# A change to a kernel

A Trainium2 kernel in raw Bass. Each change is traced through the code before it is run; then its result is given, and at the end why.

## The inputs

From the reference program:

~~~python
D_MODEL = 1024
BATCH = 1
SEQ = 512
DEPTH = 2
DEC_BATCH = 8
DEC_SEQ = 4
PAST_LEN = 256
PAGE_SIZE = 128
N_MIXERS = 2
CONV_EXPAND = 2
D_CONV = CONV_EXPAND * D_MODEL
CONV_WIDTH = 31
CONV_STATE = CONV_WIDTH - 1
N_HEADS = 16
HEAD_DIM = D_MODEL // N_HEADS
N_KV_GROUPS = 4
HEADS_PER_GROUP = N_HEADS // N_KV_GROUPS
D_ATTN = N_HEADS * HEAD_DIM
D_KV = N_KV_GROUPS * HEAD_DIM
CMP_BLOCK = 32
CMP_STRIDE = 16
CMP_HIDDEN = 2 * HEAD_DIM
SEL_BLOCK = 64
N_SELECT = 16
WINDOW = 512
N_BRANCH = 3
N_KV_SLOTS = 6
N_PAGED_SLOTS = 4
Q_BLOCK = 64
NSA_IN = 2 * D_ATTN + N_KV_SLOTS * D_KV + N_BRANCH * N_HEADS
N_CONV_LAYERS = (DEPTH + 1) // 2
N_NSA_LAYERS = DEPTH // 2
NORM_EPS = 1e-6
FORCE_SCORE = 1e4
kernel_name = "conformer_conv_nsa_hybrid_step"
_drawn_inputs = setup_inputs
def setup_inputs(seed: int = 0) -> dict:
    key = jax.random.key(seed)
    ks = jax.random.split(key, 24)
    nrm = lambda k, shape, sc: jax.random.normal(k, shape, jnp.float32) * sc
    n_pages = PAST_LEN // PAGE_SIZE
    n_used = DEC_BATCH * n_pages
    n_pool = (5 * n_used + 3) // 4
    perm = jax.random.permutation(ks[0], n_pool)
    page_table = perm[:n_used].reshape(DEC_BATCH, n_pages).astype(jnp.int32)
    win_keep = min(WINDOW, PAST_LEN)
    return {
        "x_prompt": nrm(ks[1], (BATCH, SEQ, D_MODEL), 1.0),
        "x_sample": nrm(ks[2], (DEC_BATCH, DEC_SEQ, D_MODEL), 1.0),
        "cache_kv": nrm(ks[3], (N_NSA_LAYERS, n_pool, PAGE_SIZE, N_PAGED_SLOTS, N_KV_GROUPS, HEAD_DIM), 1.0),
        "state_kv_win": nrm(ks[4], (N_NSA_LAYERS, DEC_BATCH, win_keep, 2, N_KV_GROUPS, HEAD_DIM), 1.0),
        "state_conv": nrm(ks[5], (N_CONV_LAYERS, DEC_BATCH, CONV_STATE, D_CONV), 0.5),
        "page_table": page_table,
        "norm_g": 1.0 + nrm(ks[6], (DEPTH, D_MODEL), 0.02),
        "final_norm_g": 1.0 + nrm(ks[7], (D_MODEL,), 0.02),
        "conv_w_in": nrm(ks[8], (N_CONV_LAYERS, D_MODEL, 3 * D_CONV), D_MODEL ** -0.5),
        "conv_dw_w": nrm(ks[9], (N_CONV_LAYERS, CONV_WIDTH, D_CONV), CONV_WIDTH ** -0.5),
        "conv_dw_b": nrm(ks[10], (N_CONV_LAYERS, D_CONV), 0.02),
        "conv_ln_g": 1.0 + nrm(ks[11], (N_CONV_LAYERS, D_CONV), 0.02),
        "conv_ln_b": nrm(ks[12], (N_CONV_LAYERS, D_CONV), 0.02),
        "conv_w_out": nrm(ks[13], (N_CONV_LAYERS, D_CONV, D_MODEL), D_CONV ** -0.5),
        "nsa_w_in": nrm(ks[14], (N_NSA_LAYERS, D_MODEL, NSA_IN), D_MODEL ** -0.5),
        "nsa_w_out": nrm(ks[15], (N_NSA_LAYERS, D_ATTN, D_MODEL), D_ATTN ** -0.5),
        "nsa_cmp_pe": nrm(ks[16], (N_NSA_LAYERS, 2, CMP_BLOCK, HEAD_DIM), 0.1),
        "nsa_cmp_w1": nrm(ks[17], (N_NSA_LAYERS, 2, CMP_BLOCK, HEAD_DIM, CMP_HIDDEN), (CMP_BLOCK * HEAD_DIM) ** -0.5),
        "nsa_cmp_w2": nrm(ks[18], (N_NSA_LAYERS, 2, CMP_HIDDEN, HEAD_DIM), CMP_HIDDEN ** -0.5),
    }
def setup_inputs(seed=0):
    import zlib
    import numpy as np
    out = dict(_drawn_inputs(seed))
    spreads = {}
    factors = {'final_norm_g': 2.865,
     'conv_dw_b': 3.995,
     'conv_ln_g': 7.023,
     'conv_ln_b': 8.0,
     'nsa_cmp_pe': 3.658}
    for name, (base, spread) in spreads.items():
        noise = np.random.default_rng([zlib.crc32(name.encode()), seed]).standard_normal(out[name].shape)
        drawn = base * np.exp(spread * noise) if base else spread * noise
        out[name] = jnp.asarray(drawn.astype(out[name].dtype))
    for name, factor in factors.items():
        out[name] = (out[name] * factor).astype(out[name].dtype)
    return out
~~~

## The kernel

This version passes the check below. Parts that the changes do not touch are left out, as marked.

~~~python
import numpy as np
import concourse.bass as bass
from concourse import mybir
from contextlib import ExitStack
F32 = mybir.dt.float32
F32R = mybir.dt.float32r
I32 = mybir.dt.int32
ACT = mybir.ActivationFunctionType
ALU = mybir.AluOpType
AX = mybir.AxisListType
P = 128
D = 1024
KT = D // P
NP_, NS_ = 512, 32
T = NP_ + NS_
TA = 256
TB = T - TA
Q = T // 4
SEQS, STEPS = 8, 4
DC = 2048
CT = DC // P
TAPS = 31
STATE = TAPS - 1
PTAPS = 16
PTAPS_LAST = 24
NSH = 4
NCG = 4
GW = NP_ + PTAPS_LAST - NSH
CSTEPS = TAPS - PTAPS + 2
EPS = 1e-6
HEADS, HD, GROUPS = 16, 64, 4
HPG = HEADS // GROUPS
PAST, PAGE = 256, 128
NPG = PAST // PAGE
SEL = 64
CSTRIDE, CBLK = 16, 32
NCP = (NP_ - CBLK) // CSTRIDE + 1
NCS = (PAST + STEPS - CBLK) // CSTRIDE + 1
NEG = -1e30
FLOOR = -1e28
GL = HEADS * 3
VTOK = 2 * GROUPS * HD + GL
VH = VTOK // 2
FT_KV, FT_Q, FT_Z = 8, 8, 8
FT = FT_KV + FT_Q + FT_Z
NKEY = PAST + NS_
BASE = 16512
def conv_steps_to(c):
    return CSTEPS * (c + 1) - (PTAPS_LAST - PTAPS if isinstance(c, int) and c == CT - 1 else 0)
def reaches(i, n):
    return not isinstance(i, int) or i >= n
SAMPLE_WIN = 8
def sample_unit(v):
    w, br = divmod(v, 2) if v < SAMPLE_WIN else (v - SAMPLE_WIN, 2)
    return w // 2, w % 2, br
def build(nc, io):
    ctx = ExitStack()
    with ctx:
        def at(name, shape, offset, dt=F32):
            return nc.alloc_sbuf_tensor_at(name, shape, dt, offset=offset)
        def sem(name):
            return ctx.enter_context(nc.semaphore(name))
        ROW = T * 4
        o = BASE
        X = at("X", [P, KT, T], o); o += KT * ROW
        SM = o; o += 12288
        HR = o; o += KT * ROW
        W1R = o; o += 16384
        G0 = o; o += 2 * KT * ROW
        G1 = o
        NR = 229344 - 4 * ROW
# ... lines 72 to 77 left out
        SMT = s
# ... lines 79 to 81 left out
        SMX = s
# ... lines 83 to 90 left out
        C = at("C", [P, CT, T], G0)
# ... lines 92 to 96 left out
        VS = at("VS", [P, CT, SEQS, STATE + STEPS], s); s += CT * SEQS * (STATE + STEPS) * 4
        VP = at("VP", [P, 2, STATE + NP_], s); s += 2 * 2176
# ... lines 99 to 103 left out
        G = at("G", [P, NCG, GW], s); s += NCG * GW * 4
# ... lines 105 to 112 left out
        BIAS = s
# ... lines 114 to 118 left out
        WTOK = s
# ... lines 120 to 122 left out
        PCT = at("PCT", [HD, 8, NP_], s); s += KT * VTOK * 4
        KK = at("KK", [P, 2, GROUPS, NP_ // 2], s)
        S = at("S", [P, 4, NP_], s); s += 4 * NP_ * 4
        assert s <= NR - 2048
        cache_cmp = at("cache_cmp", [P, 2, SEQS * GROUPS, P], G1)
        cache_sel = at("cache_sel", [P, SEQS, NPG, 4 * P], G1)
        s = RINGA - 2048
        KTm = at("KTm", [P, 2, 2, T], s); s += 4 * ROW
        V = at("V", [P, 5, VTOK], s); s += 5 * VTOK * 4
        PTR = s
        PT = at("PT", [P, 2, NP_], s); s += 2 * NP_ * 4
        kcs = at("kcs", [P, 2, P], s); s += 2 * P * 4
        kcp = at("kcp", [P, 2, 32], s); s += 2 * 32 * 4
        KN = at("KN", [P, 4, NS_], s); s += 4 * NS_ * 4
        assert s <= VSR
        H2 = at("H2", [P, KT, T], G0 + KT * ROW)
        Hl = at("Hl", [P, KT, T], G0 + KT * ROW, F32R)
        Hlz = at("Hlz", [P, KT, T], G1, F32R)
        ringEl = at("ringEl", [P, 3, KT, P], VSR, F32R)
        ringEh = [at("ringEh0", [P, KT, P], BIAS, F32R), at("ringEh1", [P, KT, P], PTR, F32R)]
        wtokl = at("wtokl", [P, KT, VTOK], WTOK, F32R)
        wtokh = at("wtokh", [P, KT - 1, VTOK], G0, F32R)
        wtokh_last = at("wtokh_last", [P, VTOK], SMT, F32R)
        QT = at("QT", [P, 8, T], G0)
        ZT = at("ZT", [P, 8, T], G0 + KT * ROW)
        WOq = at("WOq", [P, 4, KT, P], G0)
        W1 = at("W1", [P, 2, CBLK // 2, P], W1R)
        cbias = at("cbias", [P, 4, NP_], W1R)
        SX = at("SX", [P, 4, NP_], W1R + 4 * NP_ * 4)
        KS = [at("KS0", [P, GROUPS, NP_], W1R, F32R), at("KS1", [P, GROUPS, NP_], VSR, F32R)]
        KTl = at("KTl", [P, 2, 2, T], RINGA - 2048, F32R)
        QS = [at("QS0", [P, NP_], NR - 2048, F32R), at("QS1", [P, NP_], PTR + NP_ * 4, F32R)]
        PTB = at("PTB", [P, 2, 4, NP_], HR)
        cache_win = at("cache_win", [P, SEQS, 8 * P], HR)
        s = NR
        hp = at("hp", [P, 2, GROUPS, 32], s); s += 2 * GROUPS * 32 * 4
        hs = at("hs", [P, 2, GROUPS, SEQS * 16], s); s += 2 * SEQS * GROUPS * 16 * 4
        sbias = at("sbias", [P, 2, 2, NKEY + P], NR)
        s = SMT
        vcd = at("vcd", [HD, 2, P], s)
        s = SMX
        dist = at("dist", [P, NP_], s); s += NP_ * 4
        qblk = at("qblk", [P, SEQS, 2, 32], s); s += SEQS * 2 * 32 * 4
        slopes = at("slopes", [P, 8, 2], s); s += 64
        pe_in = at("pe_in", [P, 2, CBLK // 2], s); s += 128
        pe_hid = at("pe_hid", [P, 2], s); s += 32
        W2 = at("W2", [P, 2, HD], s); s += 512
        headsel = at("headsel", [P, 2, GL], s); s += 2 * GL * 4
        gates_c = at("gates_c", [P, 4, HEADS], s); s += 4 * HEADS * 4
        gates_sw = at("gates_sw", [P, 4, HEADS * 2], s); s += 4 * HEADS * 8
        gpair = at("gpair", [P, 4, 2, 2], s); s += 64
        nmax = at("nmax", [P, 16], s); s += 64
# ... lines 175 to 181 left out
        one = at("one", [P, 1], s)
        scrap = at("scrap", [P, 2], s + 32); s += 64
        pages = at("pages", [1, SEQS * NPG], s, I32); s += 64
        assert s <= HR, (s, HR)
        OS = at("OS", [P, 4, P], NR - 2048)
        gtmp = at("gtmp", [P, 2, 2, GL], NR - 2048)
        ps = ctx.enter_context(nc.psum_tensor("ps", [P, 8, 512], F32))
        def halves(i):
            return ((ps[:, 2 * i, 0:TA], slice(0, TA)), (ps[:, 2 * i + 1, 0:TB], slice(TA, T)))
        def prompt_of(i):
            return ps[:, 2 * i:2 * i + 2, 0:TA]
        def sample_of(i):
            return ps[:, 2 * i + 1, TA:TB]
        def quarters(ap):
            return ap.rearrange("p (j q) -> p j q", j=4)
# ... lines 197 to 287 left out
        zt_ready = sem("zt_ready")
        cs_done = sem("cs_done")
        cs_step = sem("cs_step")
        cs_exp = sem("cs_exp")
        cs_t = sem("cs_t")
        cs_kept = sem("cs_kept")
        kh_ready = sem("kh_ready")
        kh1_ready = sem("kh1_ready")
        kl_ready = sem("kl_ready")
        qh_set = sem("qh_set")
        ql_set = sem("ql_set")
        pc_set = sem("pc_set")
        bias_set = sem("bias_set")
        qk_done = sem("qk_done")
        sc_ready = sem("sc_ready")
        exp_ready = sem("exp_ready")
        gate_set = sem("gate_set")
        inv_ready = sem("inv_ready")
        p_ready = sem("p_ready")
        t_done = sem("t_done")
        pt_kept = sem("pt_kept")
        pv_done = sem("pv_done")
        ss_done = sem("ss_done")
        ss_ready = sem("ss_ready")
        ss_exp = sem("ss_exp")
# ... lines 313 to 324 left out
        def tok_bank(i):
            return 2 * i if i < 4 else 2
        def weights_at(u):
            return S[:, u % 8] if u % 8 < 4 else SX[:, u % 8 - 4]
        def w_o(n):
            return WOq[:, n] if n < 4 else WOp[:] if n == 5 else ringE[:, 2 if n == 4 else n - 6]
        def split(ap):
            return ap.rearrange("p (b t) -> p b t", b=2)
        block = ctx.enter_context(nc.Block())
        @block.sync
        def _(sp):
# ... lines 336 to 338 left out
            def load_wA(c, par, turn):
                if turn is not None:
                    sp.wait_ge(z_done, c - 1)
                sp.dma_start(ringA[:, par], io["w_a"][c]).then_inc(wA_in[par], 16)
# ... lines 343 to 357 left out
            def spread_taps(c, par, ptaps=PTAPS):
                sp.wait_ge(v_ready, 2 * c + 1)
                if reaches(c, 1):
                    sp.wait_ge(taps_done, c)
                k0, width = TAPS - ptaps, NP_ + ptaps - NSH
                for j in range(NCG):
                    for sh in range(NSH):
                        sp.dma_start(G[32 * sh:32 * sh + 32, j, 0:width],
                                     VP[32 * j:32 * j + 32, par, k0 + sh:k0 + sh + width]).then_inc(g_in, 16)
# ... lines 367 to 398 left out
            def load_cache_cmp(i):
                page = sp.value_load(pages[0:1, i:i + 1], min_val=0, max_val=io["cache_cmp"].shape[0] - 1)
                q, pg = divmod(i, NPG)
                for kv in range(2):
                    sp.dma_start(cache_cmp[:, kv, q::SEQS, pg * SEL:(pg + 1) * SEL],
                                 io["cache_cmp"][bass.ds(page, 1), :, kv].rearrange("o p g t -> (o p) g t")).then_inc(cmp_in, 16)
            for n in range(3, FT):
# ... lines 406 to 412 left out
                if n == FT_KV + 3:
                    sp.wait_ge(kv_kept, FT_KV)
                    sp.wait_ge(v_kept, 5)
                    sp.dma_start(io["kv_cmp"], KK[:]).then_inc(kk_stored, 16)
                    sp.dma_start(io["kv_cmp_s"], KN[:]).then_inc(stored, 16)
                    sp.dma_start(io["k_new"], KTm[:]).then_inc(k_stored, 16)
                    sp.dma_start(io["v_new"][:, 0:4], V[:, 0:4, 0:2 * GROUPS * HD]).then_inc(stored, 16)
                    sp.dma_start(io["v_new"][0:NS_, 4], V[0:NS_, 4, 0:2 * GROUPS * HD]).then_inc(stored, 16)
                    sp.wait_ge(hid_done, 2)
                    sp.dma_start(cbias[:], io["cbias"]).then_inc(cbias_in, 16)
            sp.wait_ge(f_done, FT)
            sp.dma_start(w_o(4), io["w_o"][4]).then_inc(wO_in[4], 16)
            for i in range(SEQS * NPG):
                page = sp.value_load(pages[0:1, i:i + 1], min_val=0, max_val=io["cache_sel"].shape[0] - 1)
                sp.dma_start(cache_sel[:, i // NPG, i % NPG, :],
                             io["cache_sel"][bass.ds(page, 1)].rearrange("o p n -> (o p) n")).then_inc(sel_in, 16)
            sp.dma_start(sbias[:], io["sbias"]).then_inc(sbias_in, 16)
            sp.dma_start(io["win_s"], io["win_state"]).then_inc(stored, 16)
            sp.wait_ge(ql_set, 16)
            for n in range(4):
                sp.dma_start(w_o(n), io["w_o"][n]).then_inc(wO_in[n], 16)
            sp.wait_ge(pc_set, 8)
            sp.dma_start(w_o(5), io["w_o"][5]).then_inc(wO_in[5], 16)
            sp.wait_ge(qk_done, 128)
            for n in range(6, KT):
                sp.dma_start(w_o(n), io["w_o"][n]).then_inc(wO_in[n], 16)
            sp.wait_ge(pv_done, 32)
            sp.dma_start(cache_win[:], io["cache_win"]).then_inc(win_in, 16)
            for k in range(KT):
                sp.wait_ge(y_ready, k + 1)
                sp.dma_start(io["y"][:, k], X[:, k]).then_inc(stored, 16)
            sp.wait_ge(stored, 16 * (4 + KT))
            sp.wait_ge(store_p, 16)
        @block.tensor
        def _(pe):
            def add_up(bank, row, first, last, n=Q):
                for j in range(4):
                    mm = nc.tensor.matmul(ps[32 * j:32 * j + 32, bank, 0:n], ones[:, 0:32], row[:, n * j:n * j + n],
                                          start=first, stop=last)
                return mm
            def spread(bank, row4, n=Q):
                for j in range(4):
                    mm = nc.tensor.matmul(ps[:, bank + j, 0:n], ones[32 * j:32 * j + 1, :], row4[32 * j:32 * j + 1, 0:n],
                                          start=True, stop=True)
                return mm
            pe.wait_ge(ones_set, 1)
# ... lines 459 to 463 left out
            def split_product(dst_of, wh, wl, xh, xl, first, last):
                for w, x, begins, ends in ((wh, xh, first, False), (wh, xl, False, False), (wl, xh, False, last)):
                    for dst, cols in dst_of:
                        mm = nc.tensor.matmul(dst, w, x[:, cols], start=begins, stop=ends)
                return mm
            def project(c, par, j, pair, done):
                pe.wait_ge(wAl_ready, 3 * c + j + 1)
                for k in range(KT):
                    if j == 0 and not reaches(c, 1):
                        pe.wait_ge(h1h_ready, k + 1)
                        pe.wait_ge(h1l_ready, k + 1)
                    mm = split_product(halves(pair), ringAh[:, j, k, :], ringAl[:, par, j, k, :],
                                       Hh[:, k, :], Xl[:, k, :], k == 0, k == KT - 1)
                mm.then_inc(done, 1)
            def add_to_mean(c):
                pe.wait_ge(conv_step, conv_steps_to(c))
                pe.wait_ge(pool_step, 7 * c + 7)
                add_up(7, C[:, c, :], c == 0, c == CT - 1).then_inc(c_summed, 1)
            def add_taps(c, diags):
                pe.wait_ge(diag_ready, c + 1)
                pe.wait_ge(g_in, 16 * NCG * NSH * (c + 1))
                if reaches(c, 1):
                    pe.wait_ge(conv_step, CSTEPS * c)
                for q, d in enumerate(diags):
                    for j in range(NCG):
                        mm = nc.tensor.matmul(ps[32 * j:32 * j + 32, 6], d[:, j, :], G[:, j, NSH * q:NSH * q + NP_],
                                              start=(q == 0), stop=(q == len(diags) - 1))
                mm.then_inc(taps_done, 1)
# ... lines 492 to 519 left out
            def out1(n, k):
                return split_product(halves(1 + (n + 1) % 3), ringCh[n % 3][:, k, :], ringCl[:, n % 3, k, :],
                                     Ch[:, k, :], Cl[:, k, :], k == 0, k == CT - 1)
            def sum_x(k):
                pe.wait_ge(squared, KT + CT + k + 1)
                add_up(0, sq[:, k % 2], k == 0, k == KT - 1).then_inc(sq_summed, 1)
# ... lines 526 to 547 left out
            def f_part(n, k, pair, low):
                return split_product(halves(pair), ringEh[n % 2][:, k, :], ringEl[:, n % 3, k, :],
                                     Hh[:, k, :], low[:, k, :], k == 0, k == KT - 1)
            def f_tile(n, pair, low=Hl):
                pe.wait_ge(wEh_ready, n + 1)
                pe.wait_ge(wEl_ready, n - 1)
                for k in range(KT):
                    mm = f_part(n, k, pair, low)
                mm.then_inc(f_done, 1)
# ... lines 557 to 583 left out
            def gate_rows():
                pe.wait_ge(v_kept, 5)
                pe.wait_ge(small_in, 96)
                for sg in range(2):
                    mm = nc.tensor.matmul(ps[:, 2 + sg, 0:GL], rowsel[:, sg, :], V[0:NS_, 4, 2 * GROUPS * HD:VTOK],
                                          start=True, stop=True)
                mm.then_inc(grow_done, 1)
            pe.wait_ge(w1_in, 32)
            pe.wait_ge(cmp_in, 32 * SEQS * NPG)
            pe.wait_ge(v_kept, 4)
            for kv in range(2):
# ... lines 595 to 642 left out
            def compressed_transpose(t):
                pe.wait_ge(cs_step, 9 * t + 9)
                if t >= 1:
                    pe.wait_ge(cs_kept, t)
                for i in range(8):
                    mm = nc.tensor.transpose(ps[0:HD, 6 + i // 4, P * (i % 4):P * (i % 4) + P],
                                             S[:, t, HD * i:HD * i + HD], ident[:])
                mm.then_inc(cs_t, 1)
            q_or_z(FT_KV + FT_Q)
            pe.wait_ge(q_kept, FT_Q)
            for t in range(4):
                if t >= 1:
                    pe.wait_ge(cs_step, 9 * t - 8)
                for h in range(HEADS):
                    g, j = divmod(h, HPG)
                    rows = slice(HD * (g % 2), HD * (g % 2) + HD)
                    col = P * (g // 2) + 32 * j
                    mm = nc.tensor.matmul(ps[:, 4 + g % 2, col:col + 32], QT[rows, HPG * (g // 2) + j, t * P:(t + 1) * P],
                                          kcp[rows, g // 2, :], start=True, stop=True)
                mm.then_inc(cs_done, 1)
                if t >= 1:
                    q_or_z(FT_KV + FT_Q + 2 * t)
                if t >= 1:
                    compressed_transpose(t - 1)
                q_or_z(FT_KV + FT_Q + 2 * t + 1)
            compressed_transpose(3)
            pe.wait_ge(zt_ready, FT_Z)
            def qk(i, u, gp):
                r, b, t = u // 8, u % 8 // 4, u % 4
                rows, n = slice(HD * r, HD * r + HD), (t + 1) * P
                if u % 8 == 0:
                    pe.wait_ge(ql_set, 2 * i + r + 1)
                if u % 4 == 0 and not reaches(i, 1):
                    pe.wait_ge(kl_ready, 2 * b + 2)
                if u >= 4 or reaches(i, 1):
                    pe.wait_ge(sc_ready, 16 * i + u - 3)
                nc.tensor.matmul(ps[:, u % 4, 0:n], QS[r][:, t * P:(t + 1) * P], KS[b][:, 2 * gp + r, 0:n],
                                 start=True, stop=False)
                nc.tensor.matmul(ps[:, u % 4, 0:n], QS[r][rows, t * P:(t + 1) * P], KTl[rows, b, gp, 0:n],
                                 start=False, stop=True).then_inc(qk_done, 1)
            def transpose(i, u):
                t = u % 4
                pe.wait_ge(p_ready, 16 * i + u + 1)
                if u >= 2 or reaches(i, 1):
                    pe.wait_ge(pt_kept, 16 * i + u - 1)
                for k in range(t + 1):
                    mm = nc.tensor.transpose(ps[:, 4 + u % 2, P * k:P * k + P], weights_at(u)[:, P * k:P * k + P], ident[:])
                mm.then_inc(t_done, 1)
            def pv(i, n, gp):
                r, b, k = n // 8, n % 8 // 4, n % 4
                out = ps[HD * r:HD * r + HD, 6 + r]
                if n % 8 == 0:
                    nc.tensor.matmul(out, vcd[:, gp, HD * r:HD * r + HD], PT[0:HD, 0, :], start=True, stop=False)
                if k == 0:
                    pe.wait_ge(pt_kept, 16 * i + n + 4)
                v = b * GROUPS * HD + (2 * gp + r) * HD
                mm = nc.tensor.matmul(out[:, P * k:NP_], V[:, k, v:v + HD], PTB[:, b, k, P * k:NP_],
                                      start=False, stop=(b == 1 and k == 3))
                if k == 3:
                    mm.then_inc(pv_done, 1)
            def attend(i, gp, last_gp):
                for u in range(16):
                    if u >= 4:
                        transpose(i, u - 4)
                    elif reaches(i, 1):
                        transpose(i - 1, u + 12)
                    if u == 8:
                        if reaches(i, 1):
                            pe.wait_ge(og, 2 * i - 1)
                        else:
                            pe.wait_ge(cs_kept, 4)
                        pe.wait_ge(pc_set, i + 1)
                    elif u == 0 and reaches(i, 2):
                        pe.wait_ge(og, 2 * i - 2)
                    qk(i, u, gp)
                    if u >= 8:
                        pv(i, u - 8, gp)
                    elif reaches(i, 1):
                        pv(i - 1, u + 8, last_gp)
            attend(0, 0, 0)
            attend(1, 0, 0)
            with pe.Fori(2, 4) as i:
                attend(i, 0, 0)
            attend(4, 1, 0)
# ... lines 727 to 734 left out
            pe.wait_ge(qblk_ready, 1)
            pe.wait_ge(sel_in, 16 * SEQS * NPG)
            def sample_scores(v):
                gp, sg, br = sample_unit(v)
# ... lines 739 to 756 left out
            def sample_transpose(v):
                br = sample_unit(v)[2]
                pe.wait_ge(ss_step, 3 * v + 3)
                if v >= 2:
                    pe.wait_ge(ss_pt, v - 1)
                for k in range(1 if br == 0 else 2):
                    mm = nc.tensor.transpose(ps[:, 2 + v % 2, P * k:P * k + P], S[:, v % 4, P * k:P * k + P], ident[:])
                if br:
                    mm = nc.tensor.transpose(ps[0:NS_, 2 + v % 2, PAST:PAST + P], S[:, v % 4, PAST:NKEY], ident[:])
                mm.then_inc(ss_t, 1)
            def sample_pv(v):
# ... lines 768 to 775 left out
                if br == 0:
                    nc.tensor.matmul(out[:, 0:P], vcs[:, gp * P:(gp + 1) * P], PT[:, v % 2, 0:P],
                                     start=True, stop=False).then_inc(ss_pv, 1)
                    return
                vnew = (br - 1) * GROUPS * HD + gp * P
# ... lines 781 to 794 left out
            def out2(n, ks, dst_of):
                for k in ks:
                    for dst, cols in dst_of:
                        mm = nc.tensor.matmul(dst, w_o(n)[:, k, :], ZT[:, k, cols], start=(k == 0), stop=(k == KT - 1))
                return mm
# ... lines 800 to 816 left out
            def sum_out(i):
                pe.wait_ge(squared, 2 * KT + CT + i + 1)
                add_up(7, sq2[:, i % 6], i == 0, i == KT - 1).then_inc(sq_summed, 1)
# ... lines 820 to 846 left out
        def _(act):
# ... lines 848 to 853 left out
            def root(n, cols=Q):
                nc.scalar.activation(scrap[:, 0:1], one[:], ACT.Sqrt)
                act.wait_ge(inv_var, n)
                nc.scalar.activation(rstd4[:, 0:cols], rstd4[:, 0:cols], ACT.Sqrt).then_inc(rstd_kept, 1)
            root(1)
            def high_wA(par, j):
                nc.scalar.activation(ringAh[:, j], ringA[:, par, j], ACT.Copy).then_inc(wAh_ready, 1)
# ... lines 861 to 905 left out
            def high_wC(n):
                if n >= 3:
                    act.wait_ge(out1_done, n - 2)
                act.wait_ge(wC_in[n % 3], 16 * (n // 3 + 1))
                nc.scalar.activation(ringCh[n % 3][:], ringC[:, n % 3], ACT.Copy).then_inc(wCh_ready, 1)
# ... lines 911 to 918 left out
            def square_x(k):
                act.wait_ge(x_added, k + 1)
                act.wait_ge(sq_summed, KT + CT + k - 1)
                nc.scalar.activation(sq[:, k % 2, :], X[:, k, :], ACT.Square).then_inc(squared, 1)
            def high_wE(n):
                if n >= FT:
                    return
                act.wait_ge(wE_in[n % 3], 16 * (n // 3 + 1))
                if n >= 2:
                    act.wait_ge(f_done, n - 1)
                nc.scalar.activation(ringEh[n % 2][:], ringE[:, n % 3], ACT.Copy).then_inc(wEh_ready, 1)
# ... lines 930 to 977 left out
            def z_tile(i):
                act.wait_ge(f_done, FT_KV + FT_Q + i + 1)
                nc.scalar.activation(split(ZT[:, i, 0:NP_]), prompt_of(i % 2), ACT.Silu)
                nc.scalar.activation(ZT[:, i, NP_:T], sample_of(i % 2), ACT.Silu).then_inc(zt_ready, 1)
            def keep_compressed(t):
                act.wait_ge(cs_t, t + 1)
                nc.scalar.activation(PCT[:, :, P * t:P * t + P].rearrange("p (a j) q -> p a j q", a=2),
                                     ps[0:HD, 6:8, :].rearrange("p a (j q) -> p a j q", j=4), ACT.Copy).then_inc(cs_kept, 1)
            for t in range(4):
# ... lines 987 to 993 left out
                if t == 3:
                    act.wait_ge(cs_step, 9 * 3 + 1)
                    for r in range(2):
                        for half in range(2):
                            nc.scalar.activation(KS[0][HD * half:HD * half + HD, r::2, :],
                                                 KTm[HD * r:HD * r + HD, 0, :, 0:NP_], ACT.Copy).then_inc(kh_ready, 1)
                z_tile(2 * t + 1)
            keep_compressed(3)
            def exp(i, u):
                n = (u % 4 + 1) * P
                act.wait_ge(sc_ready, 16 * i + u + 1)
                w = weights_at(u)[:, 0:n]
                nc.scalar.activation(w, w, ACT.Exp, scale=-1.0, bias=nmax[:, u:u + 1],
                                     accum_out=rsum[:, u:u + 1]).then_inc(exp_ready, 1)
            def copy_weights(i, u):
                turn, t = u // 4 % 2, u % 4
                act.wait_ge(t_done, 16 * i + u + 1)
                if t == 0 and (u >= 8 or reaches(i, 1)):
                    act.wait_ge(pv_done, 4 * i + u // 4 - 1)
                nc.scalar.activation(PTB[:, turn, 0:t + 1, P * t:P * t + P],
                                     ps[:, 4 + u % 2, 0:(t + 1) * P].rearrange("p (k q) -> p k q", q=P),
                                     ACT.Copy).then_inc(pt_kept, 1)
            def attend(i):
                for u in range(16):
                    if u >= 4:
                        copy_weights(i, u - 4)
                    elif reaches(i, 1):
                        copy_weights(i - 1, u + 12)
                    exp(i, u)
# ... lines 1023 to 1027 left out
            def square_out(i, n):
                if i >= 6:
                    act.wait_ge(sq_summed, 2 * KT + CT + i - 5)
                nc.scalar.activation(sq2[:, i % 6], X[:, n, :], ACT.Square).then_inc(squared, 1)
# ... lines 1032 to 1047 left out
        def _(dve):
# ... lines 1049 to 1051 left out
            def inverse_variance(n, bank, count, done, cols=Q):
                dve.wait_ge(sq_summed, done)
                nc.vector.tensor_scalar(rstd4[:, 0:cols], ps[:, bank, 0:cols], 1.0 / count, EPS,
                                        ALU.mult, ALU.add).then_inc(mean_sq, 1)
                dve.wait_ge(mean_sq, n)
                nc.vector.reciprocal(rstd4[:, 0:cols], rstd4[:, 0:cols]).then_inc(inv_var, 1)
            def normalized(dst, src, gain, factor):
                return nc.vector.scalar_tensor_tensor(quarters(dst), quarters(src), gain, factor, ALU.mult, ALU.mult)
            def low_h1(k):
                dve.wait_ge(h1h_ready, k + 1)
                nc.vector.tensor_tensor(Xl[:, k, :], X[:, k, :], Hh[:, k, :].bitcast(F32), ALU.subtract).then_inc(h1l_ready, 1)
            inverse_variance(1, 7, D, KT)
            dve.wait_ge(rstd_ready, 1)
# ... lines 1065 to 1116 left out
            for c in range(CT):
                nc.vector.tensor_tensor(quarters(C[:, c, :]), quarters(C[:, c, :]), ps[:, 4:8, 0:Q],
                                        ALU.subtract).then_inc(centered, 1)
            inverse_variance(2, 0, DC, KT + CT)
            dve.wait_ge(rstd_ready, 2)
            dve.wait_ge(squared, KT + CT)
            def scale(c):
                nc.vector.tensor_tensor(quarters(C[:, c, :]), quarters(C[:, c, :]), ps[:, 0:4, 0:Q],
                                        ALU.mult).then_inc(scaled, 1)
            for c in range(CT + 4):
                if c < CT:
                    scale(c)
                if c >= 4:
                    dve.wait_ge(ch_ready, c - 3)
                    nc.vector.tensor_tensor(Cl[:, c - 4, :], C[:, c - 4, :], Ch[:, c - 4, :].bitcast(F32),
                                            ALU.subtract).then_inc(cl_ready, 1)
            def low_wC(n):
                dve.wait_ge(wCh_ready, n + 1)
                nc.vector.tensor_tensor(ringCl[:, n % 3], ringC[:, n % 3], ringCh[n % 3][:].bitcast(F32),
                                        ALU.subtract).then_inc(wCl_ready, 1)
            low_wC(2)
            for n in range(KT):
# ... lines 1139 to 1150 left out
            def low_wE(n):
                if n >= FT:
                    return
                dve.wait_ge(wEh_ready, n + 1)
                nc.vector.tensor_tensor(ringEl[:, n % 3], ringE[:, n % 3], ringEh[n % 2][:].bitcast(F32),
                                        ALU.subtract).then_inc(wEl_ready, 1)
            def low_h(k):
                dve.wait_ge(hh_ready, k + 1)
                nc.vector.tensor_tensor(Hl[:, k, :], H2[:, k, :], Hh[:, k, :].bitcast(F32), ALU.subtract).then_inc(hl_ready, 1)
            for k in range(KT):
                normalized(H2[:, k, :], X[:, k, :], gains[:, 1, k:k + 1], ps[:, 4:8, 0:Q]).then_inc(h2_ready, 1)
# ... lines 1162 to 1164 left out
            for n in range(FT_KV):
                dve.wait_ge(wTh_ready, n + 1)
                wh = wtokh[:, n, :] if n < KT - 1 else wtokh_last[:]
                nc.vector.tensor_tensor(wtokl[:, n, :], wtok[:, n, :], wh.bitcast(F32), ALU.subtract).then_inc(wTl_ready, 1)
                if n < FT_KV - 1:
                    low_wE(n + 2)
# ... lines 1171 to 1178 left out
                else:
                    b, gp = divmod(n - 4, 2)
                    nc.vector.tensor_copy(split(KTm[:, b, gp, 0:NP_]), prompt_of(n % 4))
                    nc.vector.tensor_copy(KTm[:, b, gp, NP_:T], sample_of(n % 4)).then_inc(kv_kept, 1)
            low_wE(FT_KV + 1)
            dve.wait_ge(small_in, 96)
# ... lines 1185 to 1217 left out
            for t in range(4):
# ... lines 1219 to 1229 left out
                nc.vector.tensor_tensor(Sh, Sh, m16[:].unsqueeze(2).to_broadcast([P, HEADS, 32]),
                                        ALU.subtract).then_inc(cs_step, 1)
                dve.wait_ge(cs_exp, t + 1)
                nc.vector.tensor_reduce(s16[:], Sh, AX.X, ALU.add).then_inc(cs_step, 1)
# ... lines 1234 to 1239 left out
                dve.wait_ge(cs_step, 9 * t + 8)
                nc.vector.tensor_tensor(Sh, Sh, s16[:].unsqueeze(2).to_broadcast([P, HEADS, 32]),
                                        ALU.mult).then_inc(cs_step, 1)
                low_wE(FT_KV + FT_Q + 2 * t + 2)
            dve.wait_ge(k_stored, 16)
            dve.wait_ge(f_done, FT - 1)
            for r in range(2):
                for half in range(2):
                    nc.vector.tensor_copy(KS[1][HD * half:HD * half + HD, r::2, :],
                                          KTm[HD * r:HD * r + HD, 1, :, 0:NP_]).then_inc(kh1_ready, 1)
            def low_keys(b):
                dve.wait_ge(kh1_ready if b else kh_ready, 4)
                for r in range(2):
                    rows = slice(HD * r, HD * r + HD)
                    nc.vector.tensor_tensor(KTl[rows, b, :, 0:NP_], KTm[rows, b, :, 0:NP_],
                                            KS[b][rows, r::2, :].bitcast(F32), ALU.subtract).then_inc(kl_ready, 1)
            low_keys(0)
            low_keys(1)
            def score(i, u):
                r, n = u // 8, (u % 4 + 1) * P
                if u % 8 == 0:
                    dve.wait_ge(bias_set, 2 * i + r + 1)
                dve.wait_ge(qk_done, 16 * i + u + 1)
                if u >= 8 or reaches(i, 1):
                    dve.wait_ge(t_done, 16 * i + u - 7)
                nc.vector.memset(tick[:, u:u + 1], 0.0)
                nc.vector.tensor_tensor_reduce(weights_at(u)[:, 0:n], ps[:, u % 4, 0:n], bias[:, r, NP_ - n:NP_], -1.0, 3e38,
                                               ALU.add, ALU.min, nmax[:, u:u + 1]).then_inc(sc_ready, 1)
            def invert(i, u):
                dve.wait_ge(exp_ready, 16 * i + u + 1)
                nc.vector.reciprocal(gsc[:, u:u + 1], rsum[:, u:u + 1]).then_inc(inv_ready, 1)
            def normalize(i, u):
                r, b, t = u // 8, u % 8 // 4, u % 4
                if u == 0:
                    dve.wait_ge(gate_set, i + 1)
                dve.wait_ge(inv_ready, 16 * i + u + 1)
                w = weights_at(u)[:, 0:(t + 1) * P]
                nc.vector.tensor_scalar(w, w, gsc[:, u:u + 1], gpair[:, t, r, b:b + 1],
                                        ALU.mult, ALU.mult).then_inc(p_ready, 1)
            def set_gates(i):
                if reaches(i, 1):
                    dve.wait_ge(p_ready, 16 * i)
                nc.vector.tensor_copy(gpair[:].rearrange("p t r b -> p t (r b)"), gates_sw[:, :, bass.ds(4 * i, 4)]).then_inc(gate_set, 1)
            def gate_head(i, r):
                rows = slice(HD * r, HD * r + HD)
                dve.wait_ge(pv_done, 4 * i + 2 * r + 2)
                nc.vector.tensor_tensor(ZT[rows, i, 0:NP_], ps[rows, 6 + r, :], ZT[rows, i, 0:NP_], ALU.mult).then_inc(og, 1)
# ... lines 1287 to 1314 left out
            def sample_softmax_in(v):
                gp, sg, br = sample_unit(v)
                n, at_ = (P, NKEY) if br == 0 else (NKEY, 0)
                dve.wait_ge(ss_done, v + 1)
                if v >= 4:
                    dve.wait_ge(ss_t, v - 3)
                nc.vector.tensor_tensor_reduce(S[:, v % 4, 0:n], ps[:, v % 2, 0:n], sbias[:, gp, sg, at_:at_ + n], -1.0, 3e38,
                                               ALU.add, ALU.min, nmax[:, v:v + 1]).then_inc(ss_ready, 1)
            def sample_softmax_out(v):
                gp, sg, br = sample_unit(v)
                n = P if br == 0 else NKEY
                dve.wait_ge(ss_exp, v + 1)
                nc.vector.reciprocal(s16[:, v:v + 1], rsum[:, v:v + 1]).then_inc(ss_step, 1)
                dve.wait_ge(ss_step, 3 * v + 1)
                nc.vector.tensor_tensor(m16[:, v:v + 1], s16[:, v:v + 1], grow[:, sg, gp, br:br + 1], ALU.mult).then_inc(ss_step, 1)
                dve.wait_ge(ss_step, 3 * v + 2)
                nc.vector.tensor_scalar(S[:, v % 4, 0:n], S[:, v % 4, 0:n], m16[:, v:v + 1], None, ALU.mult).then_inc(ss_step, 1)
            def sample_copy(v):
                dve.wait_ge(ss_t, v + 1)
                if v >= 2:
                    dve.wait_ge(ss_pv, v - 1)
                if sample_unit(v)[2] == 0:
                    nc.vector.tensor_copy(PT[:, v % 2, 0:P], ps[:, 2 + v % 2, 0:P]).then_inc(ss_pt, 1)
                else:
                    nc.vector.tensor_copy(PT[:, v % 2, 0:PAST], ps[:, 2 + v % 2, 0:PAST])
                    nc.vector.tensor_copy(PT[0:NS_, v % 2, PAST:PAST + P], ps[0:NS_, 2 + v % 2, PAST:PAST + P]).then_inc(ss_pt, 1)
            def sample_keep(m):
                w = m % 4
                dve.wait_ge(ss_pv, 2 * m + 2 if m < 4 else m + 5)
                if m < 4:
                    nc.vector.tensor_copy(OS[:, w], ps[:, 4 + m % 2, 0:P]).then_inc(os_kept, 1)
                else:
                    dve.wait_ge(os_kept, w + 1)
                    nc.vector.tensor_tensor(OS[:, w], ps[:, 4 + m % 2, 0:P], OS[:, w], ALU.add).then_inc(os_kept, 1)
            def sample_gate(w):
                gp, sg = divmod(w, 2)
                dve.wait_ge(os_kept, w + 5)
                for r in range(2):
                    rows = slice(HD * r, HD * r + HD)
                    o4 = OS[rows, w].rearrange("p (s r j t) -> p r j s t", s=4, r=2, j=HPG)
                    zt = ZT[rows, HPG * gp:HPG * gp + HPG, NP_ + 16 * sg:NP_ + 16 * sg + 16]
                    zt = zt.rearrange("p j (s t) -> p j s t", s=4)
                    op = nc.vector.tensor_tensor(zt, o4[:, r], zt, ALU.mult)
                op.then_inc(og_sample, 1)
            def add_out(n):
                dve.wait_ge(out2_done, n + 1)
                if n < 4:
                    nc.vector.tensor_tensor(X[:, n, 0:NP_], ps[:, 6 + n % 2], X[:, n, 0:NP_], ALU.add).then_inc(x2_added, 1)
                else:
                    pair = (n - 4) % 3
                    nc.vector.tensor_tensor(split(X[:, n, 0:NP_]), prompt_of(pair), split(X[:, n, 0:NP_]), ALU.add)
                    nc.vector.tensor_tensor(X[:, n, NP_:T], sample_of(pair), X[:, n, NP_:T], ALU.add).then_inc(x2_added, 1)
# ... lines 1367 to 1394 left out
        def _(pool):
            def tile(c, par):
# ... lines 1397 to 1412 left out
                pool.wait_ge(pool_step, 7 * c + 6)
                nc.gpsimd.tensor_tensor(C[:, c, NP_:T], prod[:, 0, :], prod[:, 1, :], ALU.add).then_inc(pool_step, 1)
            pool.wait_ge(ones_set, 1)
            def diagonals(c, par, ptaps=PTAPS):
                if ptaps == PTAPS_LAST:
                    pool.wait_ge(gate_done, CT)
                elif reaches(c, 2):
                    pool.wait_ge(taps_done, c - 1)
                n = ptaps // NSH
                dst = diag[:, par] if ptaps == PTAPS else diag_last[:]
                w = wrep[:, :, c, TAPS - ptaps:TAPS:NSH].rearrange("p j q -> p q j").unsqueeze(3)
                nc.gpsimd.tensor_tensor(dst, istack[:].unsqueeze(1).unsqueeze(1).to_broadcast([P, n, NCG, 32]),
                                        w.to_broadcast([P, n, NCG, 32]), ALU.mult).then_inc(diag_ready, 1)
            def low_wA(c, par, j):
                pool.wait_ge(wAh_ready, 3 * c + j + 1)
                nc.gpsimd.tensor_tensor(ringAl[:, par, j], ringA[:, par, j], ringAh[:, j].bitcast(F32),
                                        ALU.subtract).then_inc(wAl_ready, 1)
            def tile_and_next(c, par):
                low_wA(c + 1, 1 - par, 0)
                low_wA(c + 1, 1 - par, 1)
                diagonals(c, par)
                tile(c, par)
                low_wA(c + 1, 1 - par, 2)
# ... lines 1436 to 1447 left out
            for n in range(2):
                pool.wait_ge(wCh_ready, n + 1)
                nc.gpsimd.tensor_tensor(ringCl[:, n], ringC[:, n], ringCh[n][:].bitcast(F32),
                                        ALU.subtract).then_inc(wCl_first, 1)
            for c in range(CT):
                pool.wait_ge(activated, c + 1)
                nc.gpsimd.tensor_tensor(C[:, c, :], C[:, c, :], Z1[:, c, :], ALU.mult).then_inc(c_gated, 1)
            for n in range(2):
                pool.wait_ge(wEh_ready, n + 1)
                nc.gpsimd.tensor_tensor(ringEl[:, n], ringE[:, n], ringEh[n][:].bitcast(F32),
                                        ALU.subtract).then_inc(wEl_first, 1)
            pool.wait_ge(h2_ready, KT)
            nc.gpsimd.memset(hp[:, :, :, NCP:32], 0.0)
            nc.gpsimd.memset(hs[:].rearrange("p v g (s c) -> p (v g s) c", c=16)[:, :, NCS:16], 0.0).then_inc(pads2_set, 1)
            pool.wait_ge(tok_done, 5)
            pool.wait_ge(store_p, 16)
            pool.wait_ge(conv_step, conv_steps_to(CT - 1))
            nc.gpsimd.memset(vcd[:], 0.0)
            nc.gpsimd.memset(qblk[:], 0.0).then_inc(zeros_set, 1)
            pool.wait_ge(small_in, 96)
            pool.wait_ge(q_kept, FT_Q)
            pool.wait_ge(grow_kept, 3)
            def head(i, r):
                rows, other = slice(HD * r, HD * r + HD), slice(HD - HD * r, 2 * HD - HD * r)
                if reaches(i, 1):
                    pool.wait_ge(qk_done, 16 * i + 8 * r - 8)
                if r and not reaches(i, 1):
                    pool.wait_ge(f_done, FT)
                if r or reaches(i, 1):
                    pool.wait_ge(bias_set, 2 * i + r)
                nc.gpsimd.tensor_copy(QS[r][rows, :], QT[rows, i, 0:NP_]).then_inc(qh_set, 1)
                pool.wait_ge(qh_set, 2 * i + r + 1)
                nc.gpsimd.tensor_tensor(ptick[other, r:r + 1], ones[other, 0:1], ones[other, 0:1], ALU.mult)
                nc.gpsimd.tensor_tensor(QS[r][other, :], QT[rows, i, 0:NP_], QS[r][rows, :].bitcast(F32),
                                        ALU.subtract).then_inc(ql_set, 1)
                if reaches(i, 1):
                    pool.wait_ge(sc_ready, 16 * i + 8 * r - 8)
                elif r == 0:
                    pool.wait_ge(f_done, FT - 1)
                pool.wait_ge(ql_set, 2 * i + r + 1)
                nc.gpsimd.tensor_tensor(bias[:, r, :], dist[:], slopes[:, i, r:r + 1].to_broadcast([P, NP_]),
                                        ALU.mult).then_inc(bias_set, 1)
            def compressed(i):
                if reaches(i, 1):
                    pool.wait_ge(pv_done, 4 * i - 1)
                else:
                    pool.wait_ge(cs_kept, 4)
                pool.wait_ge(bias_set, 2 * i + 2)
                nc.gpsimd.tensor_copy(PT[0:HD, 0, :], PCT[:, i, :]).then_inc(pc_set, 1)
            def step(i):
                head(i, 0)
                head(i, 1)
                compressed(i)
            step(0)
            with pool.Fori(1, 8) as i:
                step(i)
def feature_major(xp, xs):
    x = np.concatenate([xp.reshape(NP_, D), xs.reshape(NS_, D)], axis=0)
    return np.ascontiguousarray(x.T.reshape(KT, P, T).transpose(1, 0, 2))
def by_partition(v, n):
    return np.ascontiguousarray(v.reshape(n, P).T)
# ... lines 1509 to 1523 left out
    for gp in range(2):
# ... lines 1525 to 1540 left out
def kernel(x_prompt, x_sample, cache_kv, state_kv_win, state_conv, page_table, norm_g, final_norm_g,
# ... lines 1542 to 1545 left out
    A = np.asarray
# ... lines 1547 to 1562 left out
    def by_pairs(w, width):
        return w.reshape(-1, 2, 2, HPG, width).transpose(0, 1, 3, 2, 4).reshape(-1, HEADS * width)
# ... lines 1565 to 1593 left out
    for n, a in arrays.items():
        io[n] = nc.dram_tensor(f"in_{n}", a.shape, mybir.dt.from_np(a.dtype), kind="ExternalInput").ap()
    for n, shape in outs.items():
        io[n] = nc.dram_tensor(f"out_{n}", shape, F32, kind="ExternalOutput").ap()
# ... lines 1598 to 1618 left out
~~~

## The check

Each version is built for the chip and then run in the instruction-level simulator with its race detector on. The run must end, and the outputs must be finite and agree with the reference within bounds. A version can fail by a data race, a semaphore race, a deadlock, NaN or inf, wrong values, a read of memory that it has not written, or a refusal by the build. The simulator fills memory that was never written with NaN and refuses most reads of bytes that still belong to an earlier tile. The race detector takes semaphore waits and drains, with what follows from them, as order. Queue order serves between TensorE's matmuls and transposes, except in the row-tile case below; on another engine it does not order a compute instruction's write after an earlier compute instruction's read, whatever the distance. It also counts as data races, when nothing orders them, two engines on one PSUM bank and 32-partition quadrant, reads included; two matmuls from different row tiles of one tiling mode into one bank and quadrant; and two Pool instructions in which different Q7 cores both read or both write the same 16 partitions, the cores being counted from each operand's start partition. A wait on an engine's compute instruction covers its earlier compute instructions. Most reads of SBUF or PSUM bytes last written under another tensor's name are refused, padding included.

## Change 1, to the kernel above

~~~diff
--- before.py
+++ after.py
@@ -150,7 +150,7 @@
         cbias = at("cbias", [P, 4, NP_], W1R)
         SX = at("SX", [P, 4, NP_], W1R + 4 * NP_ * 4)
         KS = [at("KS0", [P, GROUPS, NP_], W1R, F32R), at("KS1", [P, GROUPS, NP_], VSR, F32R)]
-        KTl = at("KTl", [P, 2, 2, T], RINGA - 2048, F32R)
+        KL = [at("KL0", [P, 2, 2, T], RINGA - 2048, F32R), at("KL1", [P, 2, 2, NP_], G1 + 6 * NPG * 4 * P * 4, F32R)]
         QS = [at("QS0", [P, NP_], NR - 2048, F32R), at("QS1", [P, NP_], PTR + NP_ * 4, F32R)]
         PTB = at("PTB", [P, 2, 4, NP_], HR)
         cache_win = at("cache_win", [P, SEQS, 8 * P], HR)
@@ -159,7 +159,7 @@
         hs = at("hs", [P, 2, GROUPS, SEQS * 16], s); s += 2 * SEQS * GROUPS * 16 * 4
         sbias = at("sbias", [P, 2, 2, NKEY + P], NR)
         s = SMT
-        vcd = at("vcd", [HD, 2, P], s)
+        vcd = at("vcd", [P, 2, P], s)
         s = SMX
         dist = at("dist", [P, NP_], s); s += NP_ * 4
         qblk = at("qblk", [P, SEQS, 2, 32], s); s += SEQS * 2 * 32 * 4
@@ -297,6 +297,7 @@
         qh_set = sem("qh_set")
         ql_set = sem("ql_set")
         pc_set = sem("pc_set")
+        pt_zeroed = sem("pt_zeroed")
         bias_set = sem("bias_set")
         qk_done = sem("qk_done")
         sc_ready = sem("sc_ready")
@@ -422,10 +423,12 @@
                     sp.dma_start(cbias[:], io["cbias"]).then_inc(cbias_in, 16)
             sp.wait_ge(f_done, FT)
             sp.dma_start(w_o(4), io["w_o"][4]).then_inc(wO_in[4], 16)
-            for i in range(SEQS * NPG):
+            def load_cache_sel(i):
                 page = sp.value_load(pages[0:1, i:i + 1], min_val=0, max_val=io["cache_sel"].shape[0] - 1)
                 sp.dma_start(cache_sel[:, i // NPG, i % NPG, :],
                              io["cache_sel"][bass.ds(page, 1)].rearrange("o p n -> (o p) n")).then_inc(sel_in, 16)
+            for i in range(6 * NPG):
+                load_cache_sel(i)
             sp.dma_start(sbias[:], io["sbias"]).then_inc(sbias_in, 16)
             sp.dma_start(io["win_s"], io["win_state"]).then_inc(stored, 16)
             sp.wait_ge(ql_set, 16)
@@ -434,6 +437,8 @@
             sp.wait_ge(pc_set, 8)
             sp.dma_start(w_o(5), io["w_o"][5]).then_inc(wO_in[5], 16)
             sp.wait_ge(qk_done, 128)
+            for i in range(6 * NPG, SEQS * NPG):
+                load_cache_sel(i)
             for n in range(6, KT):
                 sp.dma_start(w_o(n), io["w_o"][n]).then_inc(wO_in[n], 16)
             sp.wait_ge(pv_done, 32)
@@ -669,16 +674,16 @@
             pe.wait_ge(zt_ready, FT_Z)
             def qk(i, u, gp):
                 r, b, t = u // 8, u % 8 // 4, u % 4
-                rows, n = slice(HD * r, HD * r + HD), (t + 1) * P
+                n = (t + 1) * P
                 if u % 8 == 0:
                     pe.wait_ge(ql_set, 2 * i + r + 1)
                 if u % 4 == 0 and not reaches(i, 1):
-                    pe.wait_ge(kl_ready, 2 * b + 2)
+                    pe.wait_ge(kl_ready, 4 * b + 4)
                 if u >= 4 or reaches(i, 1):
                     pe.wait_ge(sc_ready, 16 * i + u - 3)
                 nc.tensor.matmul(ps[:, u % 4, 0:n], QS[r][:, t * P:(t + 1) * P], KS[b][:, 2 * gp + r, 0:n],
                                  start=True, stop=False)
-                nc.tensor.matmul(ps[:, u % 4, 0:n], QS[r][rows, t * P:(t + 1) * P], KTl[rows, b, gp, 0:n],
+                nc.tensor.matmul(ps[:, u % 4, 0:n], QS[r][:, t * P:(t + 1) * P], KL[r][:, b, gp, 0:n],
                                  start=False, stop=True).then_inc(qk_done, 1)
             def transpose(i, u):
                 t = u % 4
@@ -690,13 +695,13 @@
                 mm.then_inc(t_done, 1)
             def pv(i, n, gp):
                 r, b, k = n // 8, n % 8 // 4, n % 4
-                out = ps[HD * r:HD * r + HD, 6 + r]
+                out = ps[:, 6 + r]
                 if n % 8 == 0:
-                    nc.tensor.matmul(out, vcd[:, gp, HD * r:HD * r + HD], PT[0:HD, 0, :], start=True, stop=False)
+                    nc.tensor.matmul(out, vcd[:, gp, :], PT[:, 0, :], start=True, stop=False)
                 if k == 0:
                     pe.wait_ge(pt_kept, 16 * i + n + 4)
-                v = b * GROUPS * HD + (2 * gp + r) * HD
-                mm = nc.tensor.matmul(out[:, P * k:NP_], V[:, k, v:v + HD], PTB[:, b, k, P * k:NP_],
+                v = b * GROUPS * HD + gp * P
+                mm = nc.tensor.matmul(out[:, P * k:NP_], V[:, k, v:v + P], PTB[:, b, k, P * k:NP_],
                                       start=False, stop=(b == 1 and k == 3))
                 if k == 3:
                     mm.then_inc(pv_done, 1)
@@ -711,6 +716,7 @@
                             pe.wait_ge(og, 2 * i - 1)
                         else:
                             pe.wait_ge(cs_kept, 4)
+                            pe.wait_ge(pt_zeroed, 1)
                         pe.wait_ge(pc_set, i + 1)
                     elif u == 0 and reaches(i, 2):
                         pe.wait_ge(og, 2 * i - 2)
@@ -1249,10 +1255,13 @@
                                           KTm[HD * r:HD * r + HD, 1, :, 0:NP_]).then_inc(kh1_ready, 1)
             def low_keys(b):
                 dve.wait_ge(kh1_ready if b else kh_ready, 4)
-                for r in range(2):
+                for r in (1, 0):
                     rows = slice(HD * r, HD * r + HD)
-                    nc.vector.tensor_tensor(KTl[rows, b, :, 0:NP_], KTm[rows, b, :, 0:NP_],
-                                            KS[b][rows, r::2, :].bitcast(F32), ALU.subtract).then_inc(kl_ready, 1)
+                    if r == 0:
+                        dve.wait_ge(kl_ready, 4 * b + 2)
+                    for half in (1, 0):
+                        nc.vector.tensor_tensor(KL[r][HD * half:HD * half + HD, b, :, 0:NP_], KTm[rows, b, :, 0:NP_],
+                                                KS[b][rows, r::2, :].bitcast(F32), ALU.subtract).then_inc(kl_ready, 1)
             low_keys(0)
             low_keys(1)
             def score(i, u):
@@ -1493,6 +1502,9 @@
                 else:
                     pool.wait_ge(cs_kept, 4)
                 pool.wait_ge(bias_set, 2 * i + 2)
+                if not reaches(i, 1):
+                    nc.gpsimd.memset(PT[HD:P, 0, :], 0.0).then_inc(pt_zeroed, 1)
+                    pool.wait_ge(pt_zeroed, 1)
                 nc.gpsimd.tensor_copy(PT[0:HD, 0, :], PCT[:, i, :]).then_inc(pc_set, 1)
             def step(i):
                 head(i, 0)
~~~

### Trace

1. The hunks, in order.
- `KTl` becomes `KL[0]` (same address `RINGA - 2048` as `KTm`) and `KL[1]`, shape [P,2,2,512] F32R, at `G1 + 24576`, 8192 bytes.
- `vcd` grows from 64 to 128 partitions, still at `SMT`.
- New semaphore `pt_zeroed`.
- SP: `load_cache_sel` for i 0..11 stays after `f_done >= FT`; i 12..15 move behind `qk_done >= 128`.
- `qk`: `kl_ready` wait becomes `4*b+4`; the second matmul contracts over all 128 rows of `QS[r]` and `KL[r]`.
- `pv`: output is all partitions of bank `6+r`; operands `vcd[:, gp, :]`, `PT[:, 0, :]`, `V[:, k, v:v+P]`.
- PE `attend`: waits `pt_zeroed >= 1` at i=0, u=8.
- `low_keys`: four subtractions per b, r and half in order (1,0), with a wait `kl_ready >= 4*b+2`.
- Pool `compressed(0)`: memset of `PT[HD:P, 0, :]`.

2. Does `KL1` overlap live data? One sequence of `cache_sel` is 2*512*4 = 4096 floats-bytes per partition, so offset 6*2*4*128*4 = 24576 is sequence 6, and 8192 bytes cover sequences 6 and 7 exactly. Their loads (i=12..15) follow `sp.wait_ge(qk_done, 128)`, and 128 = 8*16 is the last `qk`, the last reader of `KL1`. PE reads them after `pe.wait_ge(sel_in, 16 * SEQS * NPG)`, the full 256. Earlier tenants of G1 in the printed lines: `cache_cmp` spans 2*32*128*4 = 32768 bytes, `Hlz` 8*2176 = 17408, below 24576. `cache_cmp` is read by PE in the kv loop before the `f_tile` calls of the t loop; `dve.wait_ge(f_done, FT - 1)` precedes `low_keys` and covers those earlier PE reads. The DMA writes of `cache_cmp` precede them through `cmp_in`. Whether `wtok` or `bias` lie in that range is in lines left out; the old code filled the same bytes with `cache_sel` after `f_done >= FT`, and the new writes come one tile earlier, at `FT - 1`. The last tile reads `Hh`, `Hlz` or `Hl`, `ringEh`, `ringEl`, none printed at that offset.

3. `low_keys(0)` by hand. `KL0` aliases `KTm` byte for byte.
- r=1, half=1: reads `KTm[64:128,0]`, `KS0[64:128,1::2]`, writes `KL1[64:128,0]`; count 1.
- r=1, half=0: same reads, writes `KL1[0:64,0]`; count 2.
- `dve.wait_ge(kl_ready, 2)`.
- r=0, half=1: reads `KTm[0:64,0]`, writes `KL0[64:128,0]` over `KTm[64:128,0]`; the two r=1 readers are covered by the wait; count 3.
- r=0, half=0: reads `KTm[0:64,0]` and writes `KL0[0:64,0]`, the same bytes; count 4.

4. Is the last write ordered after the previous instruction's read? The r=0, half=1 instruction reads `KTm[0:64, 0, :, 0:512]`. The r=0, half=0 instruction writes `KL0[0:64, 0, :, 0:512]`, those very bytes. The only wait in the loop is `if r == 0: dve.wait_ge(kl_ready, 4 * b + 2)`, placed before the `half` loop; it names count 2, while the reader is count 3. Nothing stands between the two instructions. The check states that on an engine other than TensorE queue order does not order a write after an earlier read. In the old code the r=0 and r=1 instructions touched disjoint rows, each in place, and the `KTm` reads by the `KS` copies were covered by `kh_ready` and `kh1_ready`. This write-after-read on VectorE is new and unordered on every schedule. For b=1 the wait is 6, the reader is count 7, the writer count 8: the same gap again.

5. Operand legality in `low_keys`. Both inputs start at `HD*r`, the same quadrant, which is what the Trainium skill, page "VectorE: DVE Perf Modes", says the back end compares; the output's start partition may differ, and the `KS[1]` copies already shift 64 partitions. Other `KTm` readers: the store is covered by `dve.wait_ge(k_stored, 16)`, ACT's copies by `kh_ready >= 4`.

6. `qk` counts and values. b=0 waits 4, b=1 waits 8; totals match four increments per call, all from VectorE. `QS[r]` holds the high part on `rows` and the low part on `other`; `KL[r]` holds the low keys on both halves, so the product adds ql·kl, a term that belongs to the exact product. All 128 partitions of `KL[r][:, b, gp, 0:n]` are written under that name. Both matmuls now use the full row tile, which removes a row-tile concern.

7. `vcd` rows 64..127. `nc.gpsimd.memset(vcd[:], 0.0)` now covers 128 partitions under the name `vcd`, behind `tok_done >= 5`, which covers `wtokh_last` at `SMT`. Per-partition size is unchanged, 1024 bytes. Other tenants of `SMT` on partitions 64..127 are in lines left out, as is the filling of `vcd`. If rows 64..127 stay zero, they meet zeros in `PT`.

8. The `PT` memset. `PT[64:128, 0]` overlaps `ringEh1` at `PTR`; Pool has passed `f_done >= FT` in `head(0, 1)`. `QS1` sits at `PTR + 2048`, slot 1, untouched. The memset follows `bias_set >= 2`, which covers earlier Pool instructions, and `pool.wait_ge(pt_zeroed, 1)` separates it from the copy. PE waits `pt_zeroed` before `pv(0, 0)`. Later `sample_copy` writes of `PT` come after the attention phase. This closes.

9. Banks 6 and 7 in `pv`. Bank 6 (r=0) is written in `attend(i)` at u=8..15 after `og >= 2i-1`, the read by `gate_head(i-1, 0)`. Bank 7 (r=1) is written by `pv(i-1, 8..15)` in `attend(i)` at u=0..7 after `og >= 2i-2`, the read by `gate_head(i-2, 1)`; for i=1 the earlier ACT read of banks 6:8 is covered by `cs_kept >= 4`. `gate_head(i, r)` reads bank `6+r` after `pv_done >= 4i+2r+2`: i=0 gives 2 and 4, i=7 gives 30 and 32. Each bank has one head at a time, so the wider output meets no other reader. Columns `v:v+128` hold groups 2gp and 2gp+1, and rows `HD*r` select group 2gp+r, as before. The `start=True` matmul now covers all four quadrants of the bank, matching the later writes. The tail of PE `attend` is left out.

10. Weighing. Counts agree, so no deadlock appears; values are right by steps 6 and 9; `KL1` is closed by `qk_done >= 128`. The write of `KL0[0:64, b]` after the read of `KTm[0:64, b]` by the preceding VectorE instruction has no wait or drain between them and occurs in `low_keys(0)`, before any `qk`. The forecast is a data race there.

Verdict before the run: it fails with a data race (chance of passing: 10 in 100).

### Result

The version passed the check. It also gave the right result on a Trainium2 chip.

## Why change 1 passed

A near version failed with a data race:

~~~text
RaceCondition: Serialization hazard (Pool instruction with Q7 core 4 writing SBUF partitions 64-79 then Pool instruction with Q7 core 0 writing SBUF partitions 64-79): the earlier instruction is Pool instruction #261 and engine Pool is only synchronized with Pool instructions through #260 when the current instruction issues; two Q7 cores both reading, or both writing, the same 16 SBUF partitions at the same time can corrupt data and hang the Pool engine (seen on trn2 hardware). Make the Pool engine wait for the earlier instruction's completion before it issues the current one.
Earlier instruction:
[cut]
~~~

From that version to this one:

~~~diff
--- before.py
+++ after.py
@@ -1502,6 +1502,8 @@
                 else:
                     pool.wait_ge(cs_kept, 4)
+                pool.wait_ge(bias_set, 2 * i + 2)
+                if not reaches(i, 1):
                     nc.gpsimd.memset(PT[HD:P, 0, :], 0.0).then_inc(pt_zeroed, 1)
-                pool.wait_ge(bias_set, 2 * i + 2)
+                    pool.wait_ge(pt_zeroed, 1)
                 nc.gpsimd.tensor_copy(PT[0:HD, 0, :], PCT[:, i, :]).then_inc(pc_set, 1)
             def step(i):
~~~

The exposed place is the new Pool memset of `PT[HD:P, 0, :]`. By the check and the near run's message, two Pool instructions in which different Q7 cores write the same 16 partitions need a wait, with cores counted from the operand's start partition. The memset starts at partition 64, so core 0 writes 64-79. The `bias[:, r, :]` product spans all 128 partitions, so core 4 writes 64-79. On trn2 this has been seen to corrupt data and hang the engine, as the message says; no chip run of the near version is shown.

The near version issued the memset before `pool.wait_ge(bias_set, 2 * i + 2)`. Instruction #261 is likely the bias product of `head(0, 1)`, because the `ql_set` wait before it covers Pool instructions only through the preceding one, #260. Here the memset follows `bias_set >= 2`, which covers that product. Whether `pool.wait_ge(pt_zeroed, 1)` is also needed: not run.

In `low_keys`, the r=0 pair has no wait between the read of `KTm[0:64]` and its overwrite, and no race was reported, although the check's wording suggests one. Under the held rule in the Trainium skill, page "VectorE: DVE Perf Modes", the output's start quadrant goes from 2 to 0, so the second instruction starts after earlier ones finish. The page calls this a model; whether the detector applies it: not run.

The trace in hindsight. The forecast rested on step 4: "This write-after-read on VectorE is new and unordered on every schedule." Its addresses and counts (reader 3, writer 4; 7 and 8 for b=1) are right. It held, by the check's words, that only a wait or drain orders these two VectorE instructions, and step 10 and the verdict forecast a data race from that, but none was reported. The printed `for half in (1, 0)` with output `KL[r][HD * half:HD * half + HD, ...]` moves the output start from partition 64 to partition 0. Under the held rule on the VectorE page that step 5 cites, such an instruction starts only when earlier ones have finished. Step 5 noted the differing output partition but tested only legality. The pair stands unchanged in the passing version. That the hold is the reason for the detector's silence is not shown: the check names waits and drains, with what follows from them, as order, not the hold.

Step 8 closed the memset with the right line, `bias_set >= 2`, without counting cores. In step 2, "4096 floats-bytes" means 4096 bytes.

To carry over. Before calling two adjacent VectorE instructions without a wait a certain write-after-read hazard on the chip, compare the start quadrants of their inputs and outputs, since a changed quadrant holds the later one under the skill's model; the check names waits and drains, with what follows from them, as order, not the hold. For an added Pool instruction that starts above partition 0, count cores from its start partition and find the wait on the preceding Pool instruction.
